# A change to a kernel

A Trainium2 kernel in raw Bass for eight cores. Each change is traced through the code before it is run; then its result is given, and at the end why.

## The inputs

From the reference program:

~~~python
D_MODEL = 1024
BATCH = 16
SEQ = 256
DEPTH = 4
DEC_BATCH = 4
DEC_SEQ = 2048
PAST_LEN = 512
GRID_W = 64
N_MIXERS = 2
N_CONV_LAYERS = (DEPTH + 1) // 2
N_NA_LAYERS = DEPTH // 2
CONV_WIDTH = D_MODEL
CONV_K = 31
N_HEADS = 16
HEAD_DIM = D_MODEL // N_HEADS
NA_WIDTH = N_HEADS * HEAD_DIM
NA_ROW_WIN = 8
NA_COL_WIN = 16
Q_BLOCK = 128
EPS = 1e-6
NEG_INF = -1e30
def setup_inputs(seed: int = 0) -> dict:
    key = jax.random.key(seed)
    ks = jax.random.split(key, 20)
    f32 = jnp.float32
    nrm = lambda k, shape, s: jax.random.normal(k, shape, f32) * s
    return {
        'x_prompt': nrm(ks[0], (BATCH, SEQ, D_MODEL), 1.0),
        'x_sample': nrm(ks[1], (DEC_BATCH, DEC_SEQ, D_MODEL), 1.0),
        'c': nrm(ks[2], (DEC_BATCH, D_MODEL), 1.0),
        'cache_k': nrm(ks[3], (DEC_BATCH, N_NA_LAYERS, PAST_LEN, N_HEADS, HEAD_DIM), 1.0),
        'cache_v': nrm(ks[4], (DEC_BATCH, N_NA_LAYERS, PAST_LEN, N_HEADS, HEAD_DIM), 1.0),
        'c_ctx': nrm(ks[5], (D_MODEL,), 1.0),
        'norm_g': 1.0 + nrm(ks[6], (DEPTH, D_MODEL), 0.02),
        'ada_w': nrm(ks[7], (DEPTH, D_MODEL, 3 * D_MODEL), 0.5 * D_MODEL ** -0.5),
        'ada_b': nrm(ks[8], (DEPTH, 3 * D_MODEL), 0.02),
        'conv_w_in': nrm(ks[9], (N_CONV_LAYERS, D_MODEL, 3 * CONV_WIDTH), D_MODEL ** -0.5),
        'conv_dw_w': nrm(ks[10], (N_CONV_LAYERS, CONV_K, CONV_WIDTH), CONV_K ** -0.5),
        'conv_dw_b': nrm(ks[11], (N_CONV_LAYERS, CONV_WIDTH), 0.02),
        'conv_ln_g': 1.0 + nrm(ks[12], (N_CONV_LAYERS, CONV_WIDTH), 0.02),
        'conv_ln_b': nrm(ks[13], (N_CONV_LAYERS, CONV_WIDTH), 0.02),
        'conv_w_out': nrm(ks[14], (N_CONV_LAYERS, CONV_WIDTH, D_MODEL), CONV_WIDTH ** -0.5),
        'na_w_in': nrm(ks[15], (N_NA_LAYERS, D_MODEL, 4 * NA_WIDTH), D_MODEL ** -0.5),
        'na_rpb': nrm(ks[16], (N_NA_LAYERS, N_HEADS, 2 * NA_ROW_WIN - 1, 2 * NA_COL_WIN - 1), 0.1),
        'na_w_out': nrm(ks[17], (N_NA_LAYERS, NA_WIDTH, D_MODEL), NA_WIDTH ** -0.5),
        'final_g': 1.0 + nrm(ks[18], (D_MODEL,), 0.02),
    }
~~~

## The kernel

This version passes the check below. Parts that the changes do not touch are left out, as marked.

~~~python
import numpy as np
from collections import defaultdict
from contextlib import ExitStack
import concourse.bass as bass
import concourse.mybir as mybir
from concourse.bass_utils import run_bass_kernel_spmd
F32 = mybir.dt.float32
BF16 = mybir.dt.bfloat16
ALU = mybir.AluOpType
AF = mybir.ActivationFunctionType
AX = mybir.AxisListType
NCORES = 8
DEPTH = 4
D = 1024
NCH = 8
GW = 64
TP = 512
SEQ = 256
CK = 31
PAST = 512
NEG = -30000.0
EPS = 1e-6
class Tally:
    def __init__(self, nc, stack, known):
        self.nc, self.stack, self.known = nc, stack, known
        self.sems, self.count, self.at = {}, defaultdict(int), {}
    def sem(self, kind):
        if kind not in self.sems:
            self.sems[kind] = self.stack.enter_context(self.nc.semaphore("s_" + kind))
        return self.sems[kind]
    def mark(self, kind, *event, by=1):
        self.count[kind] += by
        self.at[(kind, *event)] = self.count[kind]
        return self.sem(kind), by
    def need(self, kind, *event):
        return self.sem(kind), self.known[(kind, *event)]
class Once:
    def __init__(self, eng):
        self.eng, self.seen = eng, {}
    def wait_ge(self, sem, value):
        if value > self.seen.get(sem.name, 0):
            self.seen[sem.name] = value
            self.eng.wait_ge(sem, value)
SPAN = [1584, 1568, 1296, 1280, 1024]
T0 = [0, 512, 1024, 1296, 0]
TEND = [512, 1024, 1296, 1584, 512]
LAG = 5
NU4 = 5
def tiles(l):
    return [ti for ti in range(4) if T0[ti] < SPAN[l]] + [4]
def width(l, ti):
    return 512 if ti == 4 else min(TEND[ti], SPAN[l]) - T0[ti]
def units_of(l):
    out = [("p", p, qb) for p in range(2) for qb in range(SEQ // 64)]
    out += [("s", i, cb) for i in range(SPAN[l + 1] // 256) for cb in range(4)]
    if SPAN[l + 1] % 256:
        out.append(("x", SPAN[l + 1] // 256, 0))
    return out
UNITS = {l: units_of(l) for l in (1, 3)}
def local_keys(unit):
    return SEQ if unit[0] == "p" or unit[1] == 0 else 384
def v_quads(l):
    ng = SPAN[l] // 256
    out = [[(w, g) for g in range(4)] for w in (0, 3)]
    out.append([(w, g) for w in (0, 3) for g in range(4, ng)])
    if SPAN[l] % 256:
        out.append([(2, None)])
    out.append([(4, b) for b in range(4)])
    return out
def spread_norm(l, ti):
    return l in (0, DEPTH) or ti == 4
# ... lines 72 to 76 left out
    def ada_load():
        if ada_at["load"] < len(ada_items):
            add(("adaload",) + ada_items[ada_at["load"]][1:])
            ada_at["load"] += 1
# ... lines 81 to 93 left out
    def ada_until(l):
        while ada_at["use"] < len(ada_items) and ada_items[ada_at["use"]][1] <= l:
            ada_step()
    def mods(l, ti):
        return [("mod" if l < DEPTH else "fin", l, ti, c) for c in range(NCH)]
# ... lines 99 to 141 left out
    def stat(l, ti, c):
        out = [("sq", l, ti, c)]
        if c >= 2:
            out.append(("sqm", l, ti, c - 2))
        if c == NCH - 1:
            out += [("sqm", l, ti, c - 1), ("sqm", l, ti, c), ("rstd", l, ti)]
        return out
# ... lines 149 to 201 left out
    def proj(l, n):
        out = []
        for ti in tiles(l)[:-1]:
            out.append(("k", l, n, ti))
            if ti in tiles(l + 1):
                out.append(("q", l, n, ti))
        out += [("v", l, n, i) for i in range(len(v_quads(l)) - 1)]
        out.append(("vwin", l, n))
        return out, [("k", l, n, 4), ("q", l, n, 4), ("v", l, n, len(v_quads(l)) - 1)]
# ... lines 211 to 218 left out
        def whole(item):
            if item[0] in "qkv":
                add(("ph", l, item, 0))
                add(("ph", l, item, 1))
            add(item)
        whole(own[0])
        add(("rspread", l, 4))
        for it in own[1:3]:
# ... lines 227 to 229 left out
        for it in own[3:] + prompt:
# ... lines 231 to 233 left out
        def unit(what, k):
            if 0 <= k < last:
                add((what, l) + every[k])
# ... lines 237 to 292 left out
    def stats(*which):
        return [it for ti in which for c in range(NCH) for it in stat(0, ti, c)]
# ... lines 295 to 299 left out
    before = {k: mods(0, ti) for k, ti in enumerate(tl)}
    before[0] = [("rspread", 0, 0)] + before[0]
# ... lines 302 to 309 left out
        before, behind = {2: left}, {0: [("rspread", l + 1, 4)]}
    order.extend(left)
    return order
def bank_plan(order):
    plan, freed = {}, {}
    ring = defaultdict(int)
    def take(b, *event):
        before = freed.get(b)
        freed[b] = event
        return b, before
    def turn(banks, *event):
        ring[banks] += 1
        return take(banks[ring[banks] % len(banks)], *event)
    for it in order:
        what, l = it[0], it[1]
        key = it[1:]
        if what == "ada":
            plan[it] = [take(7, "mods", *key)]
        elif what == "sqm" and it[3] == 0:
            plan[it] = [take(7, "cmp", l, it[2])]
        elif what == "sqm":
            plan[it] = [(7, None)]
        elif what == "ab":
            plan[it] = [turn((0, 1, 2, 3), "u", *key), turn((0, 1, 2, 3), "u", *key)]
        elif what == "conv":
            plan[it] = [turn((4, 5), "lsq", *key)]
        elif what == "lsum":
            plan[it] = [take(6, "ln_var", l, tiles(l + 1)[-1])] if it[2:] == (0, tiles(l)[0]) else [(6, None)]
        elif what == "z":
            plan[it] = [turn((0, 1, 2), "zgate", *key)]
        elif what == "rspread":
            plan[it] = [take(4 + tiles(0).index(it[2]) % 2 if l == 0 else 6, "scaled", *key, NCH - 1)]
        elif what == "spread":
            plan[it] = [take(b, "lnb_fill", *key) for b in ((3, 4) if it[2] == tiles(l + 1)[0] else (5, 7))]
        elif what == "out":
            plan[it] = [turn((3, 4, 5), "x", *key)]
        elif what in ("q", "k", "v"):
            event = {"q": "qt", "k": "kout" if it[3] == 4 else "kt", "v": "vout" if it[3] == len(v_quads(l)) - 1 else "v"}[what]
            event = (event,) + key
            if what == "v" and v_quads(l)[it[3]][0][0] == 2:
                event = ("vx",) + key[:2]
            plan[it] = [turn((0, 1, 2, 3, 4, 5, 7), *event) if it[2] == 0 else take(7, *event)]
        elif what == "qk":
            b = 2 * ((it[2] * len(UNITS[l]) + it[3]) % 2)
            plan[it] = [take(b, "p", *key), take(b + 1, "p", *key)]
        elif what == "pt":
            plan[it] = [take(4 + (it[2] * len(UNITS[l]) + it[3]) % 2, "ptc", *key)]
        elif what == "pv":
            plan[it] = [take(6, "onorm", *key)]
        elif what == "ot":
            b, before = take(4 + (it[2] * len(UNITS[l]) + it[3]) % 2, "attended", *key)
            plan[it] = [(b, before if before[0] == "attended" else None)]
    return plan
NT = 4
NTR = 2
def slot_plan(order):
    plan, freed, at = {}, {}, 0
    tr_plan, tr_freed, tr_at = {}, {}, 0
    zg_plan, zg_freed, zg_at = {}, {}, 0
    def take(*event):
        nonlocal at
        t, at = at % NT, at + 1
        before = freed.get(t)
        freed[t] = (event[0] + str(t),) + event[1:] if event[0].endswith("_out") else event
        return t, before
    for it in order:
        what, key = it[0], it[1:]
        if what == "mod":
            plan[it] = [take("h", *key)]
        elif what == "fin":
            plan[it] = [take("y_out", *key)]
        elif what == "ab":
            plan[it] = [take("u", *key)]
        elif what == "z" and it[1] % 2 == 0:
            plan[it] = [take("gated", *key)]
            zg_plan[it] = zg_at % 4, zg_freed.get(zg_at % 4)
            zg_freed[zg_at % 4] = ("gated",) + key
            zg_at += 1
        elif what == "z":
            plan[it] = [take("gated", *key)]
        elif what == "k" and it[3] == 4:
            plan[it] = [take("k_out", *key)]
# ... lines 392 to 399 left out
def build_program(known):
    nc = bass.Bass("TRN2", target_bir_lowering=False)
    order = work_order()
    plan = bank_plan(order)
    temps, tr_slot, zg_slot = slot_plan(order)
    def din(name, shape):
        return nc.dram_tensor(name, list(shape), F32, kind="ExternalInput").ap()
    def dout(name, shape):
        return nc.dram_tensor(name, list(shape), F32, kind="ExternalOutput").ap()
# ... lines 409 to 430 left out
    us_d = nc.dram_tensor("us", [2, NCH, 128, 15 + SPAN[0]], BF16, kind="Internal").ap()
    up_d = nc.dram_tensor("up", [2, NCH, 128, 558], BF16, kind="Internal").ap()
    rs_d = nc.dram_tensor("rs", [DEPTH + 1, 5, 512], F32, kind="Internal").ap()
    ms_d = nc.dram_tensor("ms", [2, 5, 1024], F32, kind="Internal").ap()
    with ExitStack() as st:
        T = Tally(nc, st, known)
        mark, need = T.mark, T.need
        place = {"at": 16512}
        def sb(name, shape, dt, at=None):
            n = -(-int(np.prod(shape[1:])) * (4 if dt == F32 else 2) // 32) * 32
            if at is None:
                at, place["at"] = place["at"], place["at"] + n
            assert at + n <= 229368
            return nc.alloc_sbuf_tensor_at(name, list(shape), dt, offset=at)
        XT = {ti: sb("X%d" % ti, [128, NCH, TEND[ti] - T0[ti]], F32) for ti in (0, 1, 2, 4)}
        HS = sb("HS", [128, NCH, SPAN[0]], BF16)
        HP = sb("HP", [128, NCH, TP], BF16)
        g_at = place["at"]
        GT = {ti: sb("G%d" % ti, [128, NCH, min(TEND[ti], SPAN[1]) - T0[ti]], BF16) for ti in (0, 1, 2, 4)}
        IDB = sb("IDB", [128, 128], BF16)
        IDF = sb("IDF", [128, 128], F32)
        HALF = sb("HALF", [128, 32], BF16)
        ONES = sb("ONES", [128, 1], BF16)
        POWS = sb("POWS", [128, 8], F32)
        CV = sb("CV", [128, NCH, 2], F32)
        SCT = sb("SCT", [128, NCH, 2], BF16)
        PV = sb("PVEC", [128, 11, NCH], F32)
        ADAB = sb("ADAB", [128, 4, 24], F32)
        TAPS = sb("TAPS", [128, NCH, 32], F32)
        MODS = sb("MODS", [128, 4, 2, 24], F32)
        AMOD = sb("AMOD", [128, 4, 2, NCH], F32)
        TT = [sb("T%d" % k, [128, 512], F32) for k in range(NT)]
        t_at = place["at"]
        TR = [sb("TR%d" % k, [128, 512], F32) for k in range(NTR)]
        q_at = place["at"]
        SQ = [sb("SQ%d" % k, [128, 512], BF16) for k in range(2)]
        LSQ = [sb("LSQ%d" % k, [128, 512], BF16) for k in range(2)]
        ZG = [sb("ZG%d" % k, [128, 512], BF16) for k in range(2)] + LSQ
        CMP = sb("CMP", [128, 5, 4], F32)
        RST = sb("RST", [128, 4], F32)
        MST = sb("MST", [128, 5, 2, 4], F32)
        ADAW = [sb("ADAW%d" % k, [128, NCH, 256], BF16) for k in range(2)]
        STS = sb("ST", [128, 8, 4], F32)
        ST = [STS[:, k, :] for k in range(8)]
        e_at = place["at"]
        XT[3] = sb("X3", [128, NCH, 288], F32)
        GT[3] = sb("G3", [128, NCH, 272], BF16)
        r_at = place["at"]
        ADA0 = [sb("ADA0_%d" % k, [128, NCH, 256], BF16, (g_at + 4096 * k) if k < 7 else r_at) for k in range(8)]
        WZ = {0: [sb("WZC%d" % k, [128, NCH, 512], BF16, r_at + 8192 * k) for k in range(2)],
              1: [sb("WZN%d" % k, [128, NCH, 512], BF16, r_at + 12416 * k) for k in range(2)]}
        WO = {0: [sb("WOC%d" % k, [128, NCH, 512], BF16, r_at + 16384 + 8192 * k) for k in range(2)],
              1: [sb("WON%d" % k, [128, NCH, 512], BF16, r_at + 21632 + 8192 * k) for k in range(2)]}
        CAB = [sb("CAB%d" % k, [128, NCH, 256], BF16, r_at + 8192 + 4096 * k) for k in range(2)]
        U4 = [sb("U4_%d" % k, [128, 4, 570], BF16, r_at + (16384 + 4576 * k if k < 4 else 43008)) for k in range(NU4)]
        UP = sb("UP", [128, 558], BF16, r_at + 34688)
        US0 = sb("US0", [128, 527], BF16, r_at + 35808)
        US = [sb("US%d" % k, [128, 512], BF16, r_at + 36864 + 1024 * k) for k in range(2)]
        DG = [sb("DG%d" % k, [128, 32, 32], BF16, r_at + 38912 + 2048 * k) for k in range(2)]
        LNB = [sb("LNB%d" % k, [128, 2 * 512], F32, r_at + 32768 + 4096 * k) for k in range(2)]
        NWP = [sb("NWP%d" % k, [128, NCH, 384], BF16, r_at + (41984, 17152)[k]) for k in range(2)]
        QT, KT, VW, QX = [], [], [], []
# ... lines 493 to 497 left out
        QP = sb("QP", [128, 8, 128], BF16, t_at)
        KP = sb("KP", [128, TP], BF16, r_at + 15104)
        VP = sb("VP", [128, 4, 128], BF16, r_at + 16128)
        KC = [sb("KC%d" % k, [128, PAST], BF16, r_at + 33024 + 2048 * k) for k in range(2)]
        VC = [sb("VC%d" % k, [128, 4, 128], BF16, r_at + 33024 + 2048 * k + 1024) for k in range(2)]
        TM = [sb("TM0", [128, 1920], BF16, r_at + 37120), sb("TM1", [128, 1920], BF16, e_at)]
        PB = [sb("P%d" % k, [128, 896], BF16, e_at + 3840 + 1792 * k) for k in range(3)]
        PT = [sb("PT%d" % k, [128, 7, 128], BF16, e_at + 9216 + 1792 * k) for k in range(2)]
        OS = [sb("OS%d" % k, [128, 128], BF16, e_at + 12800 + 256 * k) for k in range(3)]
        assert 12800 + 768 <= r_at - e_at and r_at + 48128 <= 229368
        PS = [st.enter_context(nc.psum_tensor("PS%d" % k, [128, 1024], F32)) for k in range(4)]
        def bank(b, n=512):
            return PS[b // 2][:, (b % 2) * 512:(b % 2) * 512 + n]
        def pt_bank(b):
            return bank(b).bitcast(BF16)
        def hid(ti, c, nt):
            return HP[:, c, :] if ti == 4 else HS[:, c, T0[ti]:T0[ti] + nt]
        def key_tokens(l, ti):
            return {0: (0, 512, 0), 1: (512, 512, 512), 2: (1024, 256, 1024), 3: (1296, 288, 1280)}[ti]
        def by_strip(ap):
            return ap.rearrange("p (g s r c) -> p g r s c", s=8, r=4, c=8)
        def by_row(ap):
            return ap.rearrange("p (g r s c) -> p g r s c", s=8, r=4, c=8)
# ... lines 521 to 536 left out
        def row_pieces(l, ti, nt, dst, src):
            if ti == 4 or l % 2 == 0:
                return [(dst[:, 0:nt], src[:, 0:nt])]
            m = nt // 256 * 256
            out = [(by_row(dst[:, g:g + 256])[:, 0], by_strip(src[:, g:g + 256])[:, 0]) for g in range(0, m, 256)]
            return out + ([(dst[:, m:nt], src[:, m:nt])] if nt > m else [])
        def keys_of(unit):
            kind, i, cb = unit
            v = (0, 1, 1, 2)[cb]
            strip = (0, 1, 3, 4)[cb]
            return (strip, 0, 2, 1152 + 256 * v) if i == 0 else (strip, i - 1, 3, 384 * v)
        def chunks_of(n, unit):
            kind, i, cb = unit
            if kind == "p":
                return [(VP, 2 * i + x) for x in range(2)]
            out = [(VW[n % 2], 24 if g == 6 else 6 * cb + g) for g in range(max(i - 1, 0), i + 2)]
            return out + [(VC[n % 2], x) for x in range(4)]
        def key_count(unit):
            return local_keys(unit) + (0 if unit[0] == "p" else PAST)
        def slot_of(l, n, u):
            return n * len(UNITS[l]) + u
        def unit_at(l, k):
            return divmod(k, len(UNITS[l]))
        sq_order = [it[1:] for it in order if it[0] == "sq"]
# ... lines 561 to 563 left out
        def tile_before(l, ti):
            return tiles(l)[tiles(l).index(ti) - 1]
        def us_prev(l, n, ti):
            if ti == 3:
                return n, 1
            return n - 1, (3 if ti == 1 and 3 in tiles(l) else ti)
        def last_out(l):
            return l, tiles(l + 1)[-1], NCH - 1
        def q_pieces(ti, n, nt):
            out = []
            for lo in (0, 64):
                if ti == 4:
                    out.append((lo, 0, 512, QP[lo:lo + 64, :, lo:lo + 64]))
                    continue
                m, b = nt // 64 * 64, T0[ti] // 64
                out.append((lo, 0, m, QT[n % 2][lo:lo + 64, b:b + m // 64, lo:lo + 64]))
                if nt > m:
                    out.append((lo, m, nt, QX[n % 2][lo:lo + 64, lo:lo + 64].rearrange("p (s r c) -> p s r c", s=2, c=8)[:, :, 0, :]))
            return out
        def tensor_program():
            pe, w = nc.tensor, Once(nc.tensor)
            def open_bank(it, x=0):
                b, emptied = plan[it][x]
                if emptied:
                    w.wait_ge(*need(*emptied))
                return b
            def token_sums(b, at, src, nt, c):
                for j in range(4):
                    ins = pe.matmul(bank(b)[0:nt // 4, at + j:at + j + 1], lhsT=src[:, j:nt:4], rhs=ONES[:],
                                    start=(c == 0 and j == 0), stop=(c == NCH - 1 and j == 3))
                return ins
            def project(b, wt, col, ti, nt, part=range(NCH)):
                for c in part:
                    ins = pe.matmul(bank(b, nt), lhsT=wt[:, c, col:col + 128], rhs=hid(ti, c, nt), start=(c == 0), stop=(c == NCH - 1))
                return ins
            w.wait_ge(*need("consts"))
            for it in order:
# ... lines 601 to 730 left out
                elif what == "qk":
# ... lines 732 to 740 left out
                    else:
# ... lines 742 to 748 left out
                        if kind == "x":
                            for x in range(ng):
                                pe.matmul(bank(b)[:, 128 + 128 * x:256 + 128 * x], lhsT=q_of, rhs=KT[s][:, 256 * (g0 + x):256 * (g0 + x) + 128],
                                          start=False, stop=(x == ng - 1))
                        else:
                            k_of = KT[s][:, 0:1536].rearrange("p (g k) -> p g k", k=256)[:, g0:g0 + ng, 32 * strip:32 * strip + 128]
                            pe.matmul(bank(b)[:, 512 - nk:512], lhsT=q_of, rhs=k_of, start=False, stop=True)
                        ins = pe.matmul(bank(b + 1)[:, :], lhsT=q_of, rhs=KC[s][:, :], start=True, stop=True)
                    ins.then_inc(*mark("s_ps", l, n, u))
                elif what == "pt":
                    _, l, n, u = it
                    k = slot_of(l, n, u)
                    chunks = chunks_of(n, UNITS[l][u])
                    w.wait_ge(*need("p", l, n, u))
                    b = open_bank(it)
                    for x in range(len(chunks)):
                        ins = pe.transpose(pt_bank(b)[:, x * 128:(x + 1) * 128], PB[k % 3][:, x * 128:(x + 1) * 128], IDB[:])
                    ins.then_inc(*mark("pt_ps", l, n, u))
                elif what == "pv":
                    _, l, n, u = it
                    unit = UNITS[l][u]
                    k = slot_of(l, n, u)
                    chunks = chunks_of(n, unit)
                    if unit[0] == "p":
                        w.wait_ge(*need("vp", l, n))
                    else:
                        w.wait_ge(*need("v", l, n, 2))
                        if unit[0] == "x":
                            w.wait_ge(*need("vx", l, n))
                        w.wait_ge(*need("vwin_in%d" % (n % 2), l, n))
                        w.wait_ge(*need("vc_in%d" % (n % 2), l, n))
                    w.wait_ge(*need("ptc", l, n, u))
                    b = open_bank(it)
                    if k >= 1:
                        w.wait_ge(*need("onorm1", l, *unit_at(l, k - 1)))
                    for x, (vt, vb) in enumerate(chunks):
                        ins = pe.matmul(bank(b)[:, 0:128], lhsT=PT[k % 2][:, x, :], rhs=vt[:, vb, :], start=(x == 0), stop=(x == len(chunks) - 1))
                    ins.then_inc(*mark("o_ps", l, n, u))
                elif what == "ot":
                    _, l, n, u = it
                    k = slot_of(l, n, u)
                    w.wait_ge(*need("onorm", l, n, u))
                    w.wait_ge(*need("onorm1", l, n, u))
                    b = open_bank(it)
                    for x in range(2):
                        ins = pe.matmul(bank(b)[:, 448:512], lhsT=OS[k % 3][:], rhs=IDB[:, 64 * x:64 * x + 64], start=(x == 0), stop=(x == 1))
                    ins.then_inc(*mark("ot_ps", l, n, u))
        def scalar_program():
            act, w = nc.scalar, Once(nc.scalar)
            def open_temp(it, x=0):
                t, emptied = temps[it][x]
                if emptied:
                    w.wait_ge(*need(*emptied))
                return TT[t]
            w.wait_ge(*need("aux"))
            act.activation(out=SCT[:], in_=CV[:], func=AF.Silu).then_inc(*mark("sct"))
            squares = 0
            for it in order:
                what, l = it[0], it[1]
                if what == "sq":
                    _, l, ti, c = it
                    nt = width(l, ti)
                    if l == 0:
                        w.wait_ge(*need("x_in%d" % ti))
                    else:
                        w.wait_ge(*need("x", l - 1, ti, c))
                    if squares >= 2:
                        w.wait_ge(*need("sq_used", *sq_order[squares - 2]))
                    act.activation(out=SQ[c % 2][:, :nt], in_=XT[ti][:, c, 0:nt], func=AF.Square).then_inc(*mark("square", l, ti, c))
                    squares += 1
                elif what == "mod":
# ... lines 820 to 822 left out
                    for dst, src in h_pieces(l, ti, c, nt, TT[temps[it][0][0]][:, :nt]):
                        ins = act.activation(out=dst, in_=src, func=AF.Identity, bias=MODS[:, l, ti // 4, c:c + 1], scale=1.0)
                    ins.then_inc(*mark("h", l, ti, c))
                elif what == "ab":
# ... lines 827 to 829 left out
                    t = open_temp(it)
                    act.activation(out=t[:, :nt], in_=bank(plan[it][1][0], nt), func=AF.Tanh, scale=0.5).then_inc(*mark("tanh", l, n, ti))
                elif what == "conv":
                    _, l, n, ti = it
                    nt = width(l + 1, ti)
                    w.wait_ge(*need("conv_ps", l, n, ti))
                    act.activation(out=GT[ti][:, n, 0:nt], in_=bank(plan[it][0][0], nt), func=AF.Identity, bias=PV[:, 5 + l // 2, n:n + 1],
                                   scale=1.0).then_inc(*mark("conv", l, n, ti))
                    k = conv_order.index((l, n, ti))
                    if k >= 2:
# ... lines 840 to 842 left out
                    act.activation(out=LSQ[k % 2][:, 0:nt], in_=bank(plan[it][0][0], nt), func=AF.Square, bias=PV[:, 5 + l // 2, n:n + 1],
                                   scale=1.0).then_inc(*mark("lsq", l, n, ti))
                elif what == "z":
                    _, l, ti, n = it
# ... lines 847 to 859 left out
                    if l % 2 == 0:
                        w.wait_ge(*need("normed", l, ti, n))
                        t = TT[temps[it][0][0]]
                        act.activation(out=t[:, :nt], in_=t[:, :nt], func=AF.Silu, bias=PV[:, 9 + l // 2, n:n + 1],
                                       scale=PV[:, 7 + l // 2, n:n + 1]).then_inc(*mark("ln_silu", l, ti, n))
                elif what == "q":
                    _, l, n, ti = it
# ... lines 867 to 873 left out
                elif what == "k":
# ... lines 875 to 877 left out
                    if ti == 4:
                        act.activation(out=KP[:, :], in_=ps, func=AF.Copy).then_inc(*mark("kt", l, n, 4))
                        t = open_temp(it)
                        act.activation(out=t[:], in_=ps, func=AF.Copy).then_inc(*mark("kout", l, n, 4))
                    else:
                        _, nt, at = key_tokens(l, ti)
                        m = nt // 256 * 256
                        ins = act.activation(out=KT[n % 2][:, at:at + m], in_=ps[:, 0:m], func=AF.Copy)
                        if nt > m:
                            w.wait_ge(*need("qpad0", l))
                            ins = act.activation(out=KT[n % 2][:, 1536:1664].rearrange("p (s r c) -> p s r c", s=4, c=8)[:, :, 0, :],
                                                 in_=ps[:, m:nt].rearrange("p (s c) -> p s c", c=8), func=AF.Copy)
                        ins.then_inc(*mark("kt", l, n, ti))
                elif what == "v" and it[3] == len(v_quads(l)) - 1:
                    _, l, n, qd = it
                    ps = bank(plan[it][0][0])
                    w.wait_ge(*need("v_ps", l, n, qd))
                    act.activation(out=VP[:].rearrange("p b f -> p (b f)"), in_=ps, func=AF.Copy).then_inc(*mark("vp", l, n))
                    t = open_temp(it)
                    act.activation(out=t[:], in_=ps, func=AF.Copy).then_inc(*mark("vout", l, n, qd))
                elif what == "v" and v_quads(l)[it[3]][0][0] != 2:
                    _, l, n, qd = it
                    quad = v_quads(l)[qd]
                    ps = bank(plan[it][0][0])
                    w.wait_ge(*need("v_ps", l, n, qd))
                    if n >= 2:
                        w.wait_ge(*need("vwin_in%d" % (n % 2), l, n - 2))
                    for win in sorted({b[0] for b in quad}):
                        gs = [b[1] for b in quad if b[0] == win]
                        lo = 128 * quad.index((win, gs[0]))
                        ins = act.activation(out=VW[n % 2][:, 6 * win + gs[0]:6 * win + gs[-1] + 1, :].rearrange("p b f -> p (b f)"),
                                             in_=ps[:, lo:lo + 128 * len(gs)], func=AF.Copy)
                    ins.then_inc(*mark("v", l, n, qd))
                elif what == "onorm":
                    _, l, n, u = it
                    k = slot_of(l, n, u)
                    w.wait_ge(*need("o_ps", l, n, u))
                    w.wait_ge(*need("inv", l, n, u))
                    w.wait_ge(*need("qpad0", l))
                    if k >= 3:
                        w.wait_ge(*need("ot_ps", l, *unit_at(l, k - 3)))
                    act.activation(out=OS[k % 3][0:64, 0:64], in_=bank(6)[0:64, 0:64], func=AF.Copy,
                                   scale=ST[k % 8][0:64, 3:4]).then_inc(*mark("onorm", l, n, u))
                elif what == "exp":
                    _, l, n, u = it
                    unit = UNITS[l][u]
                    k = slot_of(l, n, u)
                    nk = key_count(unit)
                    lo = 512 - local_keys(unit)
                    w.wait_ge(*need("max", l, n, u))
                    if k >= 3:
                        w.wait_ge(*need("pt_ps", l, *unit_at(l, k - 3)))
                    act.activation(out=PB[k % 3][:, 0:nk], in_=PS[k % 2][:, lo:lo + nk], func=AF.Exp, bias=ST[k % 8][:, 1:2], scale=1.0,
                                   accum_out=ST[k % 8][:, 2:3]).then_inc(*mark("p", l, n, u))
        def vector_program():
            dve, w = nc.vector, Once(nc.vector)
            def open_temp(it, x=0):
                t, emptied = temps[it][x]
                if emptied:
                    w.wait_ge(*need(*emptied))
                return TT[t]
            dve.memset(ONES[:], 1.0 / D)
            dve.memset(POWS[:, 0:1], -1.0)
            dve.memset(POWS[:, 1:5], -0.5).then_inc(*mark("consts"))
            w.wait_ge(*need("aux"))
            for it in order:
                what, l = it[0], it[1]
                if what == "adasum":
                    blk = it[2]
                    ps = bank(7, 4).rearrange("p (n v) -> p v n", v=2)
                    w.wait_ge(*need("ada_ps", l, blk))
                    dve.tensor_tensor(out=MODS[:, l, :, 2 * blk:2 * blk + 2], in0=ps,
                                      in1=ADAB[:, l, 2 * blk:2 * blk + 2].unsqueeze(1).to_broadcast([128, 2, 2]), op=ALU.add).then_inc(*mark("mods", l, blk))
                elif what == "amod":
# ... lines 952 to 955 left out
                elif what == "rstd":
# ... lines 957 to 960 left out
                    if k >= 1:
                        w.wait_ge(*need("rst", *stat_order[k - 1]))
                    dve.tensor_scalar(out=CMP[0:q, 0, :], in0=bank(7)[0:q, 0:4], scalar1=EPS, scalar2=None, op0=ALU.add).then_inc(*mark("cmp", l, ti))
                elif what in ("mod", "fin"):
                    _, l, ti, c = it
# ... lines 966 to 979 left out
                    dve.scalar_tensor_tensor(out=t[:, :nt], in0=XT[ti][:, c, 0:nt], scalar=(AMOD[:, l, ti // 4, c:c + 1] if l < DEPTH else PV[:, 4, c:c + 1]),
                                             in1=rstd, op0=ALU.mult, op1=ALU.mult).then_inc(*mark("scaled", l, ti, c))
                elif what == "ab":
                    _, l, n, ti = it
# ... lines 984 to 1002 left out
                elif what == "lnstat":
# ... lines 1004 to 1008 left out
                    if l > 0:
                        w.wait_ge(*need("ms_out", l - 2, tiles(l - 1)[-1]))
                    dve.tensor_copy(out=MST[0:q, x, 0, :], in_=bank(6)[0:q, y:y + 4]).then_inc(*mark("ln_mean", l, ti))
                    w.wait_ge(*need("ln_mean", l, ti))
                    dve.tensor_tensor(out=CMP[0:q, x, :], in0=MST[0:q, x, 0, :], in1=MST[0:q, x, 0, :], op=ALU.mult).then_inc(*mark("mean_sq", l, ti))
                    w.wait_ge(*need("mean_sq", l, ti))
                    dve.scalar_tensor_tensor(out=CMP[0:q, x, :], in0=bank(6)[0:q, y + 4:y + 8], scalar=EPS, in1=CMP[0:q, x, :], op0=ALU.add,
# ... lines 1016 to 1023 left out
                elif what == "z" and l % 2 == 0:
# ... lines 1025 to 1028 left out
                    w.wait_ge(*need("centred", l, ti, n))
                    dve.tensor_tensor(out=t[:, :nt], in0=t[:, :nt], in1=LNB[x][:, nt:2 * nt], op=ALU.mult).then_inc(*mark("normed", l, ti, n))
                elif what == "gate":
                    _, l, ti, n = it
# ... lines 1033 to 1038 left out
                    else:
                        w.wait_ge(*need("attended", l, NCH - 1, len(UNITS[l]) - 1))
                        left, right = GT[ti][:, n, 0:nt], TT[temps[z][0][0]]
                    dve.tensor_tensor(out=GT[ti][:, n, 0:nt], in0=left[:, :nt], in1=right[:, :nt], op=ALU.mult).then_inc(*mark("gated", l, ti, n))
                elif what == "out":
                    _, l, ti, m = it
# ... lines 1045 to 1047 left out
                    dve.scalar_tensor_tensor(out=XT[ti][:, m, 0:nt], in0=bank(plan[it][0][0], nt), scalar=MODS[:, l, ti // 4, 16 + m:17 + m],
                                             in1=XT[ti][:, m, 0:nt], op0=ALU.mult, op1=ALU.add).then_inc(*mark("x", l, ti, m))
                elif what == "v" and v_quads(l)[it[3]][0][0] == 2:
                    _, l, n, qd = it
                    ps = bank(plan[it][0][0])
                    w.wait_ge(*need("v_ps", l, n, qd))
                    w.wait_ge(*need("qpad0", l))
                    if n >= 2:
                        w.wait_ge(*need("o_ps", l, n - 2, len(UNITS[l]) - 1))
                    for s in range(4):
                        ins = dve.tensor_copy(out=VW[n % 2][32 * s:32 * s + 8, 24, :], in_=ps[32 * s:32 * s + 8, 0:128])
                    ins.then_inc(*mark("vx", l, n))
                elif what == "max":
                    _, l, n, u = it
                    unit = UNITS[l][u]
                    k = slot_of(l, n, u)
                    lo = 512 - local_keys(unit)
                    w.wait_ge(*need("s_ps", l, n, u))
                    if k >= 8:
                        w.wait_ge(*need("onorm", l, *unit_at(l, k - 8)))
                    dve.tensor_reduce(out=ST[k % 8][:, 1:2], in_=PS[k % 2][:, lo:lo + key_count(unit)], axis=AX.X, op=ALU.max,
                                      negate=True).then_inc(*mark("max", l, n, u))
                elif what == "ptcopy":
                    _, l, n, u = it
                    k = slot_of(l, n, u)
                    m = len(chunks_of(n, UNITS[l][u]))
                    w.wait_ge(*need("pt_ps", l, n, u))
                    if k >= 2:
                        w.wait_ge(*need("o_ps", l, *unit_at(l, k - 2)))
                    dve.tensor_copy(out=PT[k % 2][:, 0:m, :].rearrange("p m q -> p (m q)"),
                                    in_=pt_bank(4 + k % 2)[:, 0:128 * m]).then_inc(*mark("ptc", l, n, u))
                elif what == "onorm":
                    _, l, n, u = it
                    k = slot_of(l, n, u)
                    w.wait_ge(*need("o_ps", l, n, u))
                    w.wait_ge(*need("inv", l, n, u))
                    w.wait_ge(*need("qpad0", l))
                    if k >= 3:
                        w.wait_ge(*need("ot_ps", l, *unit_at(l, k - 3)))
                    dve.tensor_scalar(out=OS[k % 3][64:128, 64:128], in0=bank(6)[64:128, 64:128], scalar1=ST[k % 8][64:128, 3:4], scalar2=None,
                                      op0=ALU.mult).then_inc(*mark("onorm1", l, n, u))
                elif what == "gout":
                    _, l, n, u = it
                    kind, i, cb = UNITS[l][u]
                    w.wait_ge(*need("ot_ps", l, n, u))
                    ps = bank(4 + slot_of(l, n, u) % 2)[:, 448:512]
                    if kind == "p":
                        ins = dve.tensor_copy(out=GT[4][:, n, 256 * i + 64 * cb:256 * i + 64 * cb + 64], in_=ps)
                    elif kind == "x":
                        ins = dve.tensor_copy(out=GT[2][:, n, 256:272].rearrange("p (s c) -> p s c", c=8),
                                              in_=ps.rearrange("p (s r c) -> p s r c", s=2, c=8)[:, :, 0, :])
                    else:
                        rows = GT[i // 2][:, n, i % 2 * 256:i % 2 * 256 + 256].rearrange("p (r s c) -> p r s c", r=4, c=8)
                        ins = dve.tensor_copy(out=rows[:, :, 2 * cb:2 * cb + 2, :], in_=ps.rearrange("p (s r c) -> p r s c", r=4, c=8))
                    ins.then_inc(*mark("attended", l, n, u))
        def gpsimd_program():
            pool, w = nc.gpsimd, Once(nc.gpsimd)
            pool.dma_start(out=IDB[:], in_=ident_d).then_inc(*mark("idb", by=16))
            pool.dma_start(out=HALF[:], in_=half_d).then_inc(*mark("idb", by=16))
            for it in order:
                what, l = it[0], it[1]
                if what == "adaload":
                    blk = it[2]
                    if l == 0 and blk < 8:
                        pool.dma_start(out=ADA0[blk][:], in_=ada_w_d[l, blk]).then_inc(*mark("ada0_in%d" % blk, by=16))
                    else:
                        k = 12 * l + blk - 8
                        if k >= 2:
                            w.wait_ge(*need("ada_ps", (k + 6) // 12, (k + 6) % 12))
                        pool.dma_start(out=ADAW[k % 2][:], in_=ada_w_d[l, blk]).then_inc(*mark("ada_in%d" % (k % 2), l, blk, by=16))
                elif what == "xload":
                    ti = it[2]
                    pool.dma_start(out=XT[ti][:, :, 0:width(0, ti)], in_=xt_d[ti]).then_inc(*mark("x_in%d" % ti, by=16))
                elif what == "cab":
                    _, l, n = it
                    if n >= 2:
                        w.wait_ge(*need("ab_ps", l, n - 2, 4))
                    elif l > 0 and n == 0:
                        w.wait_ge(*need("o_ps", l - 1, NCH - 2, len(UNITS[l - 1]) - 1))
                    elif l > 0:
                        w.wait_ge(*need("z_ps", l - 1, tiles(l)[-1], NCH - 1))
                    pool.dma_start(out=CAB[n % 2][:], in_=cab_d[l // 2 * 8 + n]).then_inc(*mark("cab_in%d" % (n % 2), l, n, by=16))
                elif what == "upad":
                    if l > 0:
# ... lines 1132 to 1136 left out
                elif what == "taps":
# ... lines 1138 to 1142 left out
                    elif l > 0:
                        w.wait_ge(*need("max", l - 1, NCH - 1, len(UNITS[l - 1]) - 1))
                        w.wait_ge(*need("taps_in"))
                    pool.tensor_tensor(out=DG[n % 2][:], in0=HALF[:].unsqueeze(1).to_broadcast([128, 32, 32]),
                                       in1=TAPS[:, n, :].unsqueeze(2).to_broadcast([128, 32, 32]), op=ALU.mult).then_inc(*mark("taps", l, n))
                elif what == "wz":
                    _, l, blk = it
# ... lines 1150 to 1157 left out
                    elif blk == 0:
                        w.wait_ge(*need("o_ps", l, NCH - 2, len(UNITS[l]) - 1))
                    else:
                        w.wait_ge(*need("v_ps", l, NCH - 1, len(v_quads(l)) - 1))
                        w.wait_ge(*need("o_ps", l, NCH - 1, 2 * SEQ // 64 - 1))
                    src = cz_d[l // 2] if l % 2 == 0 else nz_d[l // 2]
                    pool.dma_start(out=WZ[l % 2][blk][:], in_=src[blk]).then_inc(*mark("wz_in%d" % blk, l, by=16))
                elif what == "wo":
                    _, l, blk = it
                    if l % 2 == 0:
                        w.wait_ge(*need("conv_ps", l, NCH - 1, 4))
                    else:
                        w.wait_ge(*need("o_ps", l, NCH - 1, len(UNITS[l]) - 1))
                    src = cwout_d[l // 2] if l % 2 == 0 else nwout_d[l // 2]
                    pool.dma_start(out=WO[l % 2][blk][:], in_=src[blk]).then_inc(*mark("wo_in%d" % blk, l, by=16))
                elif what == "z" and l % 2 == 0:
                    _, l, ti, n = it
# ... lines 1175 to 1181 left out
                    if emptied:
                        w.wait_ge(*need(*emptied))
                    pool.tensor_tensor(out=TT[t][:, :nt], in0=GT[ti][:, n, 0:nt], in1=LNB[x][:, 0:nt], op=ALU.subtract).then_inc(*mark("centred", l, ti, n))
                elif what == "lnstat":
                    _, l, ti = it
                    q, x = width(l + 1, ti) // 4, tiles(l + 1).index(ti)
                    w.wait_ge(*need("ln_var", l, ti))
                    pool.tensor_tensor(out=MST[0:q, x, 1, :], in0=CMP[0:q, x, :], in1=POWS[0:q, 1:5], op=ALU.pow).then_inc(*mark("mst", l, ti))
                elif what == "rstd":
                    _, l, ti = it
                    q = width(l, ti) // 4
                    w.wait_ge(*need("cmp", l, ti))
                    k = stat_order.index((l, ti))
                    if k >= 1:
                        w.wait_ge(*need("rspread_ps" if spread_norm(*stat_order[k - 1]) else "rs_out", *stat_order[k - 1]))
                    pool.tensor_tensor(out=RST[0:q, :], in0=CMP[0:q, 0, :], in1=POWS[0:q, 1:5], op=ALU.pow).then_inc(*mark("rst", l, ti))
                elif what == "nwp":
                    _, l, n = it
                    if n == 0:
                        w.wait_ge(*need("conv_ps", l - 1, NCH - 1, 4))
                    elif n == 1:
                        w.wait_ge(*need("out_ps", *last_out(l - 1)))
                    else:
                        w.wait_ge(*need("v_ps", l, n - 2, len(v_quads(l)) - 1))
                    pool.dma_start(out=NWP[n % 2][:], in_=nwp_d[l // 2 * 8 + n]).then_inc(*mark("nwp_in%d" % (n % 2), l, n, by=16))
                elif what == "qpad":
                    w.wait_ge(*need("out_ps", *last_out(l - 1)))
                    pool.memset(QT[0][:], 0.0)
                    pool.memset(QX[0][:], 0.0)
                    for k in range(3):
                        pool.memset(OS[k][:], 0.0)
                    for k in range(2):
                        pool.memset(KT[k][:, 1536:1664], 0.0)
                        ins = pool.memset(VW[k][:, 24, :], 0.0)
                    ins.then_inc(*mark("qpad0", l))
                elif what == "qpad1":
                    w.wait_ge(*need("sq_used", l, 4, NCH - 1))
                    w.wait_ge(*need("gated", l - 1, 4, NCH - 1))
                    pool.memset(QT[1][:], 0.0)
                    pool.memset(QX[1][:], 0.0).then_inc(*mark("qpad1", l))
                    w.wait_ge(*need("scaled", l, tiles(l)[-2], NCH - 1))
                    pool.memset(QP[:], 0.0).then_inc(*mark("qpad_p", l))
                elif what == "ctx":
                    _, l, n = it
                    s = n % 2
                    if n == 0:
                        w.wait_ge(*need("out_ps", *last_out(l - 1)))
                    elif n == 1:
                        w.wait_ge(*need("h", l, 3 if l == 1 else 2, NCH - 1))
                        w.wait_ge(*need("out_ps", *last_out(l - 1)))
                        w.wait_ge(*need("x", *last_out(l - 1)))
                    else:
                        w.wait_ge(*need("max", l, n - 2, len(UNITS[l]) - 1))
                        w.wait_ge(*need("o_ps", l, n - 2, len(UNITS[l]) - 1))
                    pool.dma_start(out=KC[s][:], in_=ckT_d[l // 2, n * 128:(n + 1) * 128, :]).then_inc(*mark("kc_in%d" % s, l, n, by=16))
                    pool.dma_start(out=VC[s][:], in_=cv_d[l // 2].rearrange("(b p) f -> p b f", p=128)[:, :, n * 128:(n + 1) * 128]).then_inc(
                        *mark("vc_in%d" % s, l, n, by=16))
                    pool.dma_start(out=TM[s][:], in_=tm_d[l // 2, n]).then_inc(*mark("tm_in%d" % s, l, n, by=16))
                elif what == "exp":
                    _, l, n, u = it
                    k = slot_of(l, n, u)
                    w.wait_ge(*need("p", l, n, u))
                    pool.tensor_tensor(out=ST[k % 8][:, 3:4], in0=ST[k % 8][:, 2:3], in1=POWS[:, 0:1], op=ALU.pow).then_inc(*mark("inv", l, n, u))
        def sync_program():
            sp, w = nc.sync, Once(nc.sync)
# ... lines 1247 to 1253 left out
            for it in order:
# ... lines 1255 to 1317 left out
                elif what == "vwin":
# ... lines 1319 to 1321 left out
                    if n >= 2:
                        w.wait_ge(*need("o_ps", l, n - 2, len(UNITS[l]) - 1))
                    elif n == 0:
                        w.wait_ge(*need("out_ps", *last_out(l - 1)))
# ... lines 1326 to 1349 left out
            for kind, count in ends.items():
                w.wait_ge(T.sem(kind), count)
        tensor_program()
        scalar_program()
# ... lines 1354 to 1357 left out
_NAMES = ["x_prompt", "x_sample", "c", "cache_k", "cache_v", "c_ctx", "norm_g", "ada_w", "ada_b",
          "conv_w_in", "conv_dw_w", "conv_dw_b", "conv_ln_g", "conv_ln_b", "conv_w_out",
          "na_w_in", "na_rpb", "na_w_out", "final_g"]
def _fm(v):
    return np.ascontiguousarray(np.asarray(v, np.float32).reshape(NCH, 128).T)
def _window_table(na_rpb, odd, q_group, k_group, groups):
    def strips(g, n, c0, s):
        g, s, r, c = np.meshgrid(4 * (g + np.arange(n)), c0 + 8 * np.arange(s), np.arange(4), np.arange(8), indexing="ij")
        return (g + r).reshape(-1), (s + c).reshape(-1)
    out = []
    for cb, c0 in ((0, 0), (1, 8), (3, 32)):
# ... lines 1369 to 1377 left out
def _bias_tables(na_rpb, odd):
    t = np.concatenate([_window_table(na_rpb, odd, 2, 1, 3), _window_table(na_rpb, odd, 0, 0, 2)], axis=-1)
    return np.ascontiguousarray(t.reshape(2, 8, 128, 1920))
def _taps(dw, odd):
    w = np.zeros((2, 32, D), np.float32)
    w[:, :CK] = dw[:, ::-1] if odd else dw
    return np.ascontiguousarray(w.reshape(2, 8, 4, NCH, 4, 32).transpose(2, 5, 0, 3, 1, 4).reshape(128, 2, NCH, 32))
def _blocks(w, n):
    m, _, cols = w.shape
    return np.ascontiguousarray(w.reshape(m, NCH, 128, cols // n, n).transpose(0, 3, 2, 1, 4))
def _tile(x):
    return np.ascontiguousarray(x.T.reshape(NCH, 128, x.shape[0]).transpose(1, 0, 2))
def make_in_maps(inp):
# ... lines 1391 to 1397 left out
    half = np.ascontiguousarray(np.tile(0.5 * np.eye(32, dtype=np.float32), (4, 1)))
# ... lines 1399 to 1443 left out
_CACHE = {}
def program():
    known = build_program(defaultdict(lambda: 0))[1]
    return build_program(dict(known))[0]
def kernel(**inputs):
    if "nc" not in _CACHE:
        _CACHE["nc"] = program()
    nc = _CACHE["nc"]
    in_maps = make_in_maps(inputs)
    res = run_bass_kernel_spmd(nc, in_maps, core_ids=list(range(NCORES)))
    return assemble(res.results)
~~~

## The check

Each version is built for the chip and then run in the instruction-level simulator with its race detector on. The run must end, and the outputs must be finite and agree with the reference within bounds. A version can fail by a data race, a semaphore race, a deadlock, NaN or inf, wrong values, a read of memory that it has not written, or a refusal by the build. The simulator fills memory that was never written with NaN and refuses most reads of bytes that still belong to an earlier tile.

## Change 1, to the kernel above

~~~diff
--- before.py
+++ after.py
@@ -355,7 +355,7 @@
         elif what == "pt":
             plan[it] = [take(4 + (it[2] * len(UNITS[l]) + it[3]) % 2, "ptc", *key)]
         elif what == "pv":
-            plan[it] = [take(6, "onorm", *key)]
+            plan[it] = [(6, take(60 + (it[2] * len(UNITS[l]) + it[3]) % 2, "onorm", *key)[1])]
         elif what == "ot":
             b, before = take(4 + (it[2] * len(UNITS[l]) + it[3]) % 2, "attended", *key)
             plan[it] = [(b, before if before[0] == "attended" else None)]
@@ -779,20 +779,15 @@
                         w.wait_ge(*need("vc_in%d" % (n % 2), l, n))
                     w.wait_ge(*need("ptc", l, n, u))
                     b = open_bank(it)
-                    if k >= 1:
-                        w.wait_ge(*need("onorm1", l, *unit_at(l, k - 1)))
                     for x, (vt, vb) in enumerate(chunks):
-                        ins = pe.matmul(bank(b)[:, 0:128], lhsT=PT[k % 2][:, x, :], rhs=vt[:, vb, :], start=(x == 0), stop=(x == len(chunks) - 1))
+                        ins = pe.matmul(bank(b)[:, 128 * (k % 2):128 * (k % 2) + 128], lhsT=PT[k % 2][:, x, :], rhs=vt[:, vb, :], start=(x == 0), stop=(x == len(chunks) - 1))
                     ins.then_inc(*mark("o_ps", l, n, u))
                 elif what == "ot":
                     _, l, n, u = it
                     k = slot_of(l, n, u)
                     w.wait_ge(*need("onorm", l, n, u))
-                    w.wait_ge(*need("onorm1", l, n, u))
                     b = open_bank(it)
-                    for x in range(2):
-                        ins = pe.matmul(bank(b)[:, 448:512], lhsT=OS[k % 3][:], rhs=IDB[:, 64 * x:64 * x + 64], start=(x == 0), stop=(x == 1))
-                    ins.then_inc(*mark("ot_ps", l, n, u))
+                    pe.transpose(pt_bank(b)[:, 896:1024], OS[k % 3][:], IDB[:]).then_inc(*mark("ot_ps", l, n, u))
         def scalar_program():
             act, w = nc.scalar, Once(nc.scalar)
             def open_temp(it, x=0):
@@ -913,11 +908,10 @@
                     k = slot_of(l, n, u)
                     w.wait_ge(*need("o_ps", l, n, u))
                     w.wait_ge(*need("inv", l, n, u))
-                    w.wait_ge(*need("qpad0", l))
                     if k >= 3:
                         w.wait_ge(*need("ot_ps", l, *unit_at(l, k - 3)))
-                    act.activation(out=OS[k % 3][0:64, 0:64], in_=bank(6)[0:64, 0:64], func=AF.Copy,
-                                   scale=ST[k % 8][0:64, 3:4]).then_inc(*mark("onorm", l, n, u))
+                    act.activation(out=OS[k % 3][:], in_=bank(6)[:, 128 * (k % 2):128 * (k % 2) + 128], func=AF.Copy,
+                                   scale=ST[k % 8][:, 3:4]).then_inc(*mark("onorm", l, n, u))
                 elif what == "exp":
                     _, l, n, u = it
                     unit = UNITS[l][u]
@@ -1076,29 +1070,20 @@
                         w.wait_ge(*need("o_ps", l, *unit_at(l, k - 2)))
                     dve.tensor_copy(out=PT[k % 2][:, 0:m, :].rearrange("p m q -> p (m q)"),
                                     in_=pt_bank(4 + k % 2)[:, 0:128 * m]).then_inc(*mark("ptc", l, n, u))
-                elif what == "onorm":
-                    _, l, n, u = it
-                    k = slot_of(l, n, u)
-                    w.wait_ge(*need("o_ps", l, n, u))
-                    w.wait_ge(*need("inv", l, n, u))
-                    w.wait_ge(*need("qpad0", l))
-                    if k >= 3:
-                        w.wait_ge(*need("ot_ps", l, *unit_at(l, k - 3)))
-                    dve.tensor_scalar(out=OS[k % 3][64:128, 64:128], in0=bank(6)[64:128, 64:128], scalar1=ST[k % 8][64:128, 3:4], scalar2=None,
-                                      op0=ALU.mult).then_inc(*mark("onorm1", l, n, u))
                 elif what == "gout":
                     _, l, n, u = it
                     kind, i, cb = UNITS[l][u]
                     w.wait_ge(*need("ot_ps", l, n, u))
-                    ps = bank(4 + slot_of(l, n, u) % 2)[:, 448:512]
-                    if kind == "p":
-                        ins = dve.tensor_copy(out=GT[4][:, n, 256 * i + 64 * cb:256 * i + 64 * cb + 64], in_=ps)
-                    elif kind == "x":
-                        ins = dve.tensor_copy(out=GT[2][:, n, 256:272].rearrange("p (s c) -> p s c", c=8),
-                                              in_=ps.rearrange("p (s r c) -> p s r c", s=2, c=8)[:, :, 0, :])
-                    else:
-                        rows = GT[i // 2][:, n, i % 2 * 256:i % 2 * 256 + 256].rearrange("p (r s c) -> p r s c", r=4, c=8)
-                        ins = dve.tensor_copy(out=rows[:, :, 2 * cb:2 * cb + 2, :], in_=ps.rearrange("p (s r c) -> p r s c", r=4, c=8))
+                    for lo in (0, 64):
+                        ps = pt_bank(4 + slot_of(l, n, u) % 2)[lo:lo + 64, 896 + lo:960 + lo]
+                        if kind == "p":
+                            ins = dve.tensor_copy(out=GT[4][lo:lo + 64, n, 256 * i + 64 * cb:256 * i + 64 * cb + 64], in_=ps)
+                        elif kind == "x":
+                            ins = dve.tensor_copy(out=GT[2][lo:lo + 64, n, 256:272].rearrange("p (s c) -> p s c", c=8),
+                                                  in_=ps.rearrange("p (s r c) -> p s r c", s=2, c=8)[:, :, 0, :])
+                        else:
+                            rows = GT[i // 2][lo:lo + 64, n, i % 2 * 256:i % 2 * 256 + 256].rearrange("p (r s c) -> p r s c", r=4, c=8)
+                            ins = dve.tensor_copy(out=rows[:, :, 2 * cb:2 * cb + 2, :], in_=ps.rearrange("p (s r c) -> p r s c", r=4, c=8))
                     ins.then_inc(*mark("attended", l, n, u))
         def gpsimd_program():
             pool, w = nc.gpsimd, Once(nc.gpsimd)
@@ -1208,8 +1193,6 @@
                     w.wait_ge(*need("out_ps", *last_out(l - 1)))
                     pool.memset(QT[0][:], 0.0)
                     pool.memset(QX[0][:], 0.0)
-                    for k in range(3):
-                        pool.memset(OS[k][:], 0.0)
                     for k in range(2):
                         pool.memset(KT[k][:, 1536:1664], 0.0)
                         ins = pool.memset(VW[k][:, 24, :], 0.0)
~~~

### Trace

1. Hunks in order.
 - `bank_plan`, "pv": still bank 6, but the release key becomes 60 or 61 by unit parity.
 - PE "pv": drops the `onorm1` wait and writes columns `128*(k%2)` onward of bank 6.
 - PE "ot": drops `onorm1`; two accumulating matmuls into fp32 columns 448:512 become one bf16 transpose into bf16 columns 896:1024.
 - ACT "onorm": drops `qpad0` and writes all of `OS[k % 3]` from a 128-column half of bank 6.
 - DVE "onorm": removed, with semaphore `onorm1`.
 - DVE "gout": two copies, on partitions 0:64 and 64:128.
 - Pool "qpad": drops the `OS` memsets.

2. Arithmetic of the new transpose. `q_pieces` puts one head on partitions 0:64 with query columns 0:64, and the other head on 64:128 with columns 64:128. Output rows 0:64 therefore belong to the first head, and the useful blocks of the [128,128] product are [0:64,0:64] and [64:128,64:128]. After the transpose, feature rows lo:lo+64 need query columns lo:lo+64. "gout" reads `[lo:lo+64, 896 + lo:960 + lo]`, exactly those, and writes the same partitions of `GT`. The off-diagonal blocks are finite and unread. Values agree.

3. Operand legality. `OS` and `IDB` are bf16, and the output is the bf16 view of a 512-column fp32 bank, 1024 bf16 columns. Columns 896:1024 are bytes 1792 to 2047, inside the bank. "pt" has at most 7 chunks, ending at 896. The run has unit step and even length, so by the Trainium skill's PSUM page each element lands at its own address. ACT reads PSUM with a [128,1] scale, which is legal.

4. Is `OS` written too early without `qpad0`? `OS` lies at `e_at + 12800` to 13568. `X3` takes 9216 bytes and `G3` 4352, so `OS` covers the tail of `G3`, chunks 6 and 7. The old memset waited for `out_ps` of `last_out(l - 1)`. The new write waits for `o_ps`, marked by a PE matmul queued after those output matmuls. The Trainium skill's TensorE page states that matmuls start and complete in program order, so the last `G3` read is over. The DVE and Pool accesses to `G3` feed those matmuls. For layer 3, `tiles(3)` has no tile 3 at all. Closed by `w.wait_ge(*need("o_ps", l, n, u))`.

5. Are all `OS` bytes written before the transpose? `out=OS[k % 3][:]` covers 128x128, and "ot" waits on `onorm`. Reuse at k >= 3 waits on `ot_ps` of k-3. The memsets are no longer needed. `qpad0` is still marked by the last `VW` memset, so its other waits keep their source.

6. Semaphores. `onorm1` disappears from every printed waiter; left-out lines cannot be checked for it. The `attended` increment sits on the second DVE copy, and the Trainium skill describes that queue as strict FIFO. `ST` reuse: `max` at k >= 8 waits on `onorm` of k-8, now the only reader of column 3, for all 128 rows.

7. Other users of bank 6. Key 6 no longer records `onorm`, so does "rspread" come too early after attention? The row statistics of layer l+1 come from `x` of layer l, which comes from the gate, whose DVE branch waits on `attended` of the last unit, which follows `ot_ps`, which follows `onorm`. Conversely, the first pv follows q and k projections that use `h`, which follows `scaled`. Both directions are ordered through data.

8. Accumulation bits. pv(k) starts with `start=True`, clearing the bits of all of bank 6. Group k-1 had already issued all its matmuls on the same engine, so no open sum is lost, and its data bytes remain. Closed.

9. Bank 6 between PE and ACT. Slots: k=0 columns 0:128, key 60, no earlier event; k=1 columns 128:256, key 61, none; k=2 columns 0:128, key 60, waits `onorm` of 0; in general pv(k) waits `onorm` of k-2. The last unit does likewise. Before the change pv(k) waited for `onorm` of k-1 and `onorm1` of k-1. Question: what now keeps pv(1)'s matmul, writing bank 6 columns 128:256 on partitions 0:127, away from ACT's `onorm` of 0, reading bank 6 columns 0:128 on the same partitions?

10. Candidates. pv(1) waits `ptc` of 1, from `pt_ps` of 1, from `p` of 1. That reaches ACT's `exp` of 1, which need not follow `onorm` of 0: their order in ACT's queue is set in left-out lines. The wait on `onorm` of k-1 in "ot" would close the gap only if ot(k-1) is queued before pv(k); the unit order is in left-out lines (na_a). In `bank_plan`, the test for `before[0] == "attended"` on ot has a use only if two ots meet on one bank with no pt between, which points to ot trailing by a unit or more. No printed line orders pv(k) after `onorm` of k-1; the key split exists to remove that order.

11. Does disjointness of columns help? The PSUM page of the Trainium skill states that a PE write and a ScalarE read of one bank and quadrant collide even on disjoint columns, without arbitration. Both accesses cover all four quadrants of bank 6. This is an unordered bank conflict.

12. The "ot" transpose shares bank 4 or 5 with `ptcopy`. Its plan gives `None` after a `ptc` event, and `onorm1`, a DVE event, is gone from its waits. Whether DVE may still be copying a later unit's pt there depends on the left-out order. It is a second possible conflict. On the other hand, if the earlier version already overlapped the two there, the detector may tolerate disjoint columns; this cannot be decided from the print.

13. Weighing. Values, operands, `OS` coverage and semaphore counts hold. The fault met first is the PE write of pv(k) into bank 6 while ACT may still read unit k-1 from it, now guarded only by k-2. A PSUM bank conflict is the forecast, with real doubt left by the unseen unit order and the granularity of the detector.

Verdict before the run: it fails with a data race (chance of passing: 38 in 100).

### Result

The version failed with a data race.

~~~text
PsumBankConflict: PSUM bank conflict (core 0): Activation READ(PS3) and the earlier PE WRITE(PS3) both use PSUM bank 6, partitions 0-31, and nothing orders them: the earlier instruction is PE instruction #3890 and engine Activation is only synchronized with PE instructions through #3885.
Prior Instruction I-4484 :  PE Matmult out=[dt.float32@PS3_set+128:[[1024, 128], [1, 128]]] in=[dt.bfloat16@VP_128_set+128:[[512, 128], [1, 128]], dt.bfloat16@PT1_139_set+128:[[896, 128], [1, 128]]] start_tensor_calc=False stop_tensor_calc=True tile_size=(128, 128) tile_position=(0, 0)  update:S[s_o_ps]++1
Current Instruction I-20791 : ACT Activation out=[dt.bfloat16@OS0_140_set:[[128, 128], [1, 128]]] in=[dt.float32@PS3_set:[[1024, 128], [1, 128]], 0, dt.float32@ST_82_set+3:[[32, 128], [1, 1]], 0] func=ActivationFunctionType.Copy  update:S[s_onorm]++1
~~~

## Trying a fix

Steps 9 to 11 found it. The PE write at PS3+128, instruction #3890, is a prompt unit's pv in the odd half; ACT's `OS0` read at PS3 is ordered only through #3885. Keys 60 and 61 dropped the bank's release, so key 6 must return.

~~~diff
--- before.py
+++ after.py
@@ -356,5 +356,5 @@
             plan[it] = [take(4 + (it[2] * len(UNITS[l]) + it[3]) % 2, "ptc", *key)]
         elif what == "pv":
-            plan[it] = [(6, take(60 + (it[2] * len(UNITS[l]) + it[3]) % 2, "onorm", *key)[1])]
+            plan[it] = [take(6, "onorm", *key)]
         elif what == "ot":
             b, before = take(4 + (it[2] * len(UNITS[l]) + it[3]) % 2, "attended", *key)
~~~

Every pv now waits for the previous unit's `onorm`, the only reader of its result in bank 6, and the row spread again sees that release. The kernel before the change had this wait, so a deadlock is unlikely. The single normalise and the bf16 transpose stay. The remaining risk is step 12: without `onorm1`, "ot" may meet `ptcopy` in bank 4 or 5, depending on the left-out unit order. Chance of passing: 85 in 100.

The patched version passed the check.

The run confirms that one release per unit on bank 6 suffices; the patched version was not run on a chip. It cures the fault and gives up the overlap of pv(k) with `onorm` of k-1, so the alternating columns now buy nothing. "Every pv" is too wide: the first pv of an attention layer takes the release that "rspread" left, `"scaled"`. Step 12's pair drew no report, and no run tested it alone.

## Why change 1 failed

The rule comes from the message and the Trainium skill's PSUM page: two engines in one bank and quadrant conflict even on disjoint columns, so two column ranges of one bank are not two buffers. Before the change, pv(k) waited for `onorm` and `onorm1` of k-1. On a chip, overlap raises `PSUM_COLLISION` and mostly spoils the read.

The trace in hindsight. Steps 9 to 11 decided it. One detail of step 9 is too wide: slots 0 and 1 have no earlier event on keys 60 and 61 in layer 1 only. In layer 3 those keys still carry the `onorm` of layer 1's last units, which leaves the finding as it is. Step 1 calls the 128 columns a half of bank 6, but they are a quarter of its 512.

Step 10 left the unit order open; the message settles the part that matters, since nothing orders the write against the read.

Step 12 asked whether the detector tolerates disjoint columns: it does not, as 0:128 against 128:256 was reported. Its second suspicion, "ot" against `ptcopy` in bank 4 or 5, concerns lines that stand unchanged in the patched version, whose run reported nothing there; `pv` waits for `ptc` of its own unit, so only a later unit's `ptcopy` is in question, and what orders that one against "ot" is not in the printed lines.

To carry over. When a PSUM buffer is doubled, check that the halves lie in different banks (or quadrants), or else that an access by one engine is still ordered against the other engine's access to the neighbouring half when the wait is relaxed from k-1 to k-2.
